# A change to a kernel

A Trainium2 kernel in raw Bass. Each change is traced through the code before it is run; then its result is given, and at the end why.

## The inputs

From the reference program:

~~~python
D_MODEL = 1024
BATCH = 1
SEQ = 1024
DEPTH = 1
CTX_LEN = 256
GRID_W = 64
D_MIX = D_MODEL
GLA_WIDTH = D_MIX // 2
CONV_WIDTH = D_MIX // 4
POOL_WIDTH = D_MIX - GLA_WIDTH - CONV_WIDTH
GLA_HEADS = 4
GLA_DV = GLA_WIDTH // GLA_HEADS
GLA_DK = GLA_DV // 2
GLA_KEY_WIDTH = GLA_HEADS * GLA_DK
GATE_RANK = 16
GATE_TAU = 16.0
CHUNK = 64
CONV_K = 3
CONV_HEADS = 4
POOL_WINDOWS = (2, 4, 8, 16)
POOL_GROUP = POOL_WIDTH // len(POOL_WINDOWS)
D_FF = 4 * D_MODEL
N_MOD = 6
EPS = 1e-6
Q_OFF = 0
K_OFF = Q_OFF + GLA_KEY_WIDTH
V_OFF = K_OFF + GLA_KEY_WIDTH
G_OFF = V_OFF + GLA_WIDTH
R_OFF = G_OFF + 2 * GATE_RANK
CB_OFF = R_OFF + GLA_WIDTH
CC_OFF = CB_OFF + CONV_WIDTH
CH_OFF = CC_OFF + CONV_WIDTH
P_OFF = CH_OFF + CONV_WIDTH
IN_COLS = P_OFF + POOL_WIDTH
kernel_name = 'hybrid_gla_conv_pool_dit_trunk'
_drawn_inputs = setup_inputs
def setup_inputs(seed: int = 0) -> dict:
    key = jax.random.key(seed)
    ks = jax.random.split(key, 20)
    f32 = jnp.float32
    nrm = lambda k, shape, s: jax.random.normal(k, shape, f32) * s
    return {
        'x': nrm(ks[0], (BATCH, SEQ, D_MODEL), 1.0),
        'c': nrm(ks[1], (BATCH, D_MODEL), 1.0),
        'ctx': nrm(ks[2], (BATCH, CTX_LEN, D_MODEL), 1.0),
        'c_ctx': nrm(ks[3], (D_MODEL,), 1.0),
        'w_mod': nrm(ks[4], (DEPTH, D_MODEL, N_MOD * D_MODEL), 0.5 * D_MODEL ** -0.5),
        'b_mod': nrm(ks[5], (DEPTH, N_MOD * D_MODEL), 0.02),
        'norm1_w': 1.0 + nrm(ks[6], (DEPTH, D_MODEL), 0.02),
        'norm2_w': 1.0 + nrm(ks[7], (DEPTH, D_MODEL), 0.02),
        'w_in': nrm(ks[8], (DEPTH, D_MODEL, IN_COLS), D_MODEL ** -0.5),
        'gla_gate_w': nrm(ks[9], (DEPTH, 2, GATE_RANK, GLA_KEY_WIDTH), GATE_RANK ** -0.5),
        'gla_gate_b': jax.random.uniform(ks[10], (DEPTH, 2, GLA_KEY_WIDTH), f32, 1.0, 5.0),
        'gla_norm_w': 1.0 + nrm(ks[11], (DEPTH, GLA_DV), 0.02),
        'conv_w': nrm(ks[12], (DEPTH, CONV_K, CONV_WIDTH), CONV_K ** -0.5),
        'pool_w': nrm(ks[13], (DEPTH, len(POOL_WINDOWS), POOL_GROUP, POOL_GROUP), POOL_GROUP ** -0.5),
        'pool_scale': 1.0 + nrm(ks[14], (DEPTH, POOL_WIDTH), 0.02),
        'w_out': nrm(ks[15], (DEPTH, D_MIX, D_MODEL), D_MIX ** -0.5),
        'w_mlp1': nrm(ks[16], (DEPTH, D_MODEL, D_FF), D_MODEL ** -0.5),
        'w_mlp2': nrm(ks[17], (DEPTH, D_FF, D_MODEL), D_FF ** -0.5),
        'final_norm_w': 1.0 + nrm(ks[18], (D_MODEL,), 0.02),
    }
def setup_inputs(seed=0):
    import zlib
    import numpy as np
    out = dict(_drawn_inputs(seed))
    spreads = {}
    factors = {'norm1_w': 6.302,
     'norm2_w': 41.263,
     'gla_gate_w': 2.749,
     'gla_norm_w': 64.0,
     'pool_scale': 64.0,
     'final_norm_w': 8.427,
     'ctx': 5.58,
     'c_ctx': 8.0,
     'gla_gate_b': 3.481}
    for name, (base, spread) in spreads.items():
        noise = np.random.default_rng([zlib.crc32(name.encode()), seed]).standard_normal(out[name].shape)
        drawn = base * np.exp(spread * noise) if base else spread * noise
        out[name] = __import__('jax').numpy.asarray(drawn.astype(out[name].dtype))
    for name, factor in factors.items():
        out[name] = (out[name] * factor).astype(out[name].dtype)
    return out
~~~

## The kernel

This version passes the check below. Parts that the changes do not touch are left out, as marked.

~~~python
from contextlib import ExitStack
import concourse.bass as bass
from concourse import mybir
F32 = mybir.dt.float32
F32R = mybir.dt.float32r
U8 = mybir.dt.uint8
U32 = mybir.dt.uint32
ALU = mybir.AluOpType
ACT = mybir.ActivationFunctionType
P = 128
D = 1024
KT = D // P
# ... lines 13 to 15 left out
HALF = 512
# ... lines 17 to 29 left out
KIB = 1024
LINE = 256
# ... lines 32 to 46 left out
PARTS = ((ACC_A, 0, 0, True), (ACC_C, 1, 1, True), (ACC_A, 0, 1, False), (ACC_C, 0, 1, False),
# ... lines 48 to 99 left out
MODS_EARLY, MODS_LATE = (0, 2), (1, 3)
IN_GATES = ((0, 1), (2, 3), (4, 5), (6, 7))
MOD_SLOT = {34 + 4 * _i: KT + _i for _i in range(KT)}
NLATE = 2 * KT
for _g, _q in enumerate((36, 68)):
    put(_q // 8, _q % 8, "md", _g)
for _jobs in PLAN.values():
    _jobs.sort(key=lambda job: (job[0] != "O"))
MIX_ORDER = [0, 1, 6, 7, 4, 2, 3, 5]
GROUPS = 4
ROWS = 32 * GROUPS
FILL = (10, 2)
LOW_AT = 3
H_ORDER = (4, 5, 6, 7, 0, 1, 2, 3)
OUT_DVE = (6, 6)
OUT_POOL = tuple(KT - _n for _n in OUT_DVE)
OUT_ORDER = ((0, 1, 2, 6, 3, 7, 4, 5), (0, 1, 2, 3, 6, 4, 7, 5))
BANKED = ("vt", "kt", "kc", "cs", "u", "A", "ns", "pl", "md")
SMALL = [(_name, _j) for _j in range(KT) for _name in ("rows", "turn")]
for _t in range(NPROJ):
    for _s in range(KT):
        SMALL += [job for job in PLAN.get((_t, _s), ()) if job[0] in BANKED]
S_OF = {job: s for s, job in enumerate(SMALL)}
COLS = {}
_at = 0
for _name, _w in (("cc", 2 * KT), ("bmod", 6 * KT), ("n1", KT), ("n2", KT), ("fw", KT), ("gb", 4),
                  ("gnw", 1), ("cw", 6), ("ps", 2), ("eps", 1), ("one", 1),
                  ("ident", P), ("ones", P), ("inv", 2 * SEG), ("maskf", P), ("maskb", P), ("pw", 2 * P)):
    COLS[_name] = (_at, _at + _w)
    _at += _w
NSMALL = _at
NFIRST = COLS["inv"][0]
# ... lines 132 to 138 stand in the diff
            start = cursor[0]
            cursor[0] += (nbytes + 31) // 32 * 32
            assert cursor[0] <= nc.sbuf_usable_end, cursor
            return start
        raw_at, w_hi_at, w_lo_at = area(8 * KIB), area(8 * KIB), area(8 * KIB)
        raw = at("raw", [P, 2, KT, P], F32, raw_at)
        w_hi = at("w_hi", [P, 2, KT, P], F32R, w_hi_at)
        w_lo = at("w_lo", [P, 2, KT, P], F32R, w_lo_at)
        HA = area(64 * KIB)
# ... lines 148 to 159 stand in the diff
        def one_col(name, i, rows=slice(0, P)):
# ... lines 161 to 169 stand in the diff
        wg_parts = at("wg_parts", [P, KT, 4 * RANK], F32R, STATE)
        PM = area(NSEG * PADW)
        pmask = at("pmask", [P, NSEG, PADW], U8, PM)
        wg = at("wg", [P, KT, 32], F32, PM)
        EARLY = area(4 * KIB)
        gw = at("gw", [P, HEADS, P], F32, EARLY)
        gw_parts = at("gw_parts", [P, HEADS, P], F32R, EARLY)
        gmask = at("gmask", [P, NA], U8, EARLY + 2 * KIB)
        a_f = at("a_f", [P, 4, P], F32, EARLY)
        a_b = at("a_b", [P, 4, P], F32, EARLY + 2 * KIB)
        VCT1 = area(2 * KIB)
        vct1 = at("vct1", [P, HEADS * DV], F32, VCT1)
        a_sum = at("a_sum", [P, 4, P], F32, VCT1)
        ZB = area(16 * KIB)
        ZC = area(16 * KIB)
        ZA = area(16 * KIB)
        ZD = area(8 * KIB)
        ZE = area(16 * KIB)
# ... lines 188 to 194 stand in the diff
        squares_c = at("squares_c", [P, KT, NC], F32, ZT + 8 * KIB)
        rs1 = at("rs1", [P, NA], F32, ZF)
# ... lines 197 to 202 stand in the diff
        vtok = at("vtok", [P, TT, HEADS * DV], F32, ZC)
        ku = at("ku", [P, HEADS, N], F32, ZA)
        t1 = at("t1", [P, NA], F32, ZD)
        ktok = at("ktok", [P, 2, TT, P], F32, ZD)
        vtmp = at("vtmp", [P, NA], F32, ZE)
        mbuf = at("mbuf", [P, 2, N], F32, ZE + 8 * KIB)
        vct0 = at("vct0", [P, HEADS * DV], F32, ZE + 5 * KIB)
        ypool = at("ypool", [P, 2, N], F32, ZE)
        yconv = at("yconv", [P, 2, N], F32, ZE + 8 * KIB)
# ... lines 212 to 228 left out
        X = at("X", [P, KT, N], F32, ZB)
        h_hi = [at("h_hi0", [P, KT, HALF], F32R, ZA + 16 * KIB), at("h_hi1", [P, KT, HALF], F32R, HA)]
        h_lo = [at("h_lo0", [P, KT, HALF], F32R, ZB), at("h_lo1", [P, KT, HALF], F32R, HA + 16 * KIB)]
        SUM_AT = {1: HA + 32 * KIB, 2: HA + 48 * KIB, 4: ZA, 6: ZB + 16 * KIB}
# ... lines 233 to 235 left out
        assert nc.sbuf_usable_end - ZG >= 10 * KIB
# ... lines 237 to 240 left out
        hid = [at("hid0", [P, 2, N], F32, ZG), at("hid1", [P, 2, N], F32, w_lo_at)]
        part_sum = at("part_sum", [P, 2, 2, P], F32, ZG + 8 * KIB)
        held = at("held", [P, KP, P], F32, ZG + 8 * KIB)
        sqx = at("sqx", [P, KT, N], F32, HA + 32 * KIB)
        LATE = ZB - 12 * KIB
        assert LATE >= SMALL_AT + NFIRST * 4
        macc_late = at("macc_late", [P, 2, N], F32, LATE + 4 * KIB)
        t_tmp = at("t_tmp", [P, 2, HALF], F32, w_hi_at + 4 * KIB)
# ... lines 249 to 252 left out
        STAGE_AT = {0: w_hi_at, 3: HA, 5: HA + 4 * KIB, 1: HA + 16 * KIB, 2: HA + 20 * KIB, 4: ZA + 40 * KIB, 6: ZA + 44 * KIB}
        stage = [at(f"stage{n}", [P, 2, HALF], F32R, STAGE_AT[n]) for n in range(NPART)]
        T_EVEN = ((ZA, ZA + 4 * KIB), (ZA + 8 * KIB, ZA + 12 * KIB), (HA + 8 * KIB, HA + 12 * KIB),
                  (HA + 24 * KIB, HA + 28 * KIB), (ZB + 16 * KIB, ZB + 20 * KIB), (ZB + 24 * KIB, ZB + 28 * KIB),
                  (w_lo_at, w_lo_at + 4 * KIB))
        T_LAST = {0: HA + 48 * KIB, 3: HA + 52 * KIB, 1: HA + 56 * KIB, 5: HA + 60 * KIB, 2: HA + 32 * KIB,
                  4: HA + 36 * KIB, 6: HA + 40 * KIB}
# ... lines 260 to 262 left out
        XR_AT = {0: ZA + 16 * KIB, 1: ZA + 20 * KIB, 2: ZB, 3: ZB + 4 * KIB, 4: ZA + 24 * KIB, 5: ZA + 28 * KIB,
                 6: ZB + 8 * KIB, 7: ZB + 12 * KIB}
        XR = [at(f"XR{m}", [P, N], F32, XR_AT[m]) for m in range(KT)]
        RAW_AT = (ZA + 56 * KIB, raw_at)
# ... lines 267 to 271 left out
        main = ctx.enter_context(nc.psum_tensor("main", [P, 2, N], F32))
        ob = ctx.enter_context(nc.psum_tensor("ob", [P, N], F32))
        sm = ctx.enter_context(nc.psum_tensor("sm", [P, 2, HALF], F32))
        def sem(name):
            return ctx.enter_context(nc.semaphore(name))
# ... lines 277 to 299 left out
        small_free = [sem("small_free0"), sem("small_free1")]
# ... lines 301 to 326 left out
        mods_late = sem("mods_late")
# ... lines 328 to 409 left out
        def small_freed(s):
            return small_free[s % 2], s // 2 + 1
# ... lines 412 to 471 left out
        def _(sp):
            sp.dma_start(small[:, 0:NFIRST], small_in[:, 0:NFIRST]).then_inc(small_in_done, 16)
# ... lines 474 to 481 left out
            def load_mod(n):
                if n >= 2:
                    sp.wait_ge(mod_taken, n - 1)
                sp.dma_start(mbuf[:, n % 2, :], wm2[MODS_EARLY[n // KT], n % KT]).then_inc(mbuf_loaded[n % 2], 16)
# ... lines 486 to 495 left out
            sp.dma_start(small[:, NFIRST:NSMALL], small_in[:, NFIRST:NSMALL]).then_inc(masks_loaded, 16)
# ... lines 497 to 508 left out
            def load_late(i):
                if i >= 4:
                    sp.wait_ge(late_taken, i - 3)
                sp.dma_start(mbuf_late[:, i % 4, :], wm2[MODS_LATE[i % 2], i // 2]).then_inc(late_loaded[i % 4], 16)
# ... lines 513 to 530 left out
            def load_w1(pair, b, stream):
                for row in range(2):
                    sp.dma_start(raw1[b][:, row, :, :].rearrange("p k c -> p (k c)"),
                                 wstream[bass.ds(stream + row, 1)].rearrange("a p c -> p (a c)")).then_inc(w1_loaded[b], 16)
# ... lines 535 to 627 left out
        def _(pool):
# ... lines 629 to 635 left out
            link(pool.tensor_scalar(hi, wg[:, :, :], 1.0, None, ALU.mult))
            pool.tensor_tensor(lo, wg[:, :, :], hi.bitcast(F32), ALU.subtract).then_inc(wg_split, 1)
            def split(b, n, linked):
                pool.tensor_tensor(w_hi[:, b, :, :], raw[:, b, :, :], ones.unsqueeze(1).broadcast_to([P, KT, P]),
                                   ALU.mult).then_inc(linked, 1)
# ... lines 641 to 643 left out
            def backward_states(h):
# ... lines 645 to 648 left out
                for q in range(NCH - 1):
# ... lines 650 to 652 left out
                    pool.tensor_tensor(scaled_state[DK:P, :], tst[DK:P, h % 2, c, :], decay[DK:P, h, c:c + 1].broadcast_to([DK, DV]),
                                       ALU.mult).then_inc(states_scaled, 1)
# ... lines 655 to 657 left out
            for t in range(NPROJ):
# ... lines 659 to 667 left out
                if t >= 2 and PROJ[t - 2] in ("P0", "P1"):
# ... lines 669 to 672 left out
                    a = COLS["inv"][0] + i * SEG
                    link(pool.tensor_tensor(y, y, small[:, a:a + SEG].unsqueeze(1).broadcast_to([P, NSEG, SEG]), ALU.mult))
# ... lines 675 to 746 left out
            for n, half in enumerate((1, 0)):
                cols = slice(half * HALF, (half + 1) * HALF)
                pool.wait_ge(rs3_copied, n + 1)
                for k in range(OUT_DVE[n], KT):
                    pool.tensor_tensor(XR[k][:, cols], XR[k][:, cols], rs2[:, cols], ALU.mult).then_inc(out_scaled, 1)
        @block.tensor
        def _(pe):
            def of_a(k):
                return a_hi[:, k, :], a_lo[:, k, :]
            def product(bank, slot, parts, order=range(KT), ready=None, after=None):
                for n, k in enumerate(order):
# ... lines 758 to 761 left out
                    for w, x, begin, end in ((w_hi, h, first, False), (w_hi, l, False, False), (w_lo, h, False, last)):
                        for half in range(2):
                            ins = pe.matmul(main[:, bank, half * HALF:(half + 1) * HALF], w[:, slot, k, :],
# ... lines 765 to 768 left out
            def half_product(bank, slot, parts, half, order=range(KT), ready=None, within=None, beside=None):
                for n, k in enumerate(order):
# ... lines 771 to 777 left out
                    for w, x, begin, end in ((w_hi, h, n == 0, False), (w_hi, l, False, False),
                                             (w_lo, h, False, n == KT - 1)):
                        ins = pe.matmul(main[:, bank, half * HALF:(half + 1) * HALF], w[:, slot, k, :],
                                        x[:, half * HALF:(half + 1) * HALF], start=begin, stop=end)
                return ins
            def squares_summed(acc_made, nth, s_out, half):
                pe.wait_ge(acc_made, KT + half)
                cols = slice(half * HALF, (half + 1) * HALF)
                pe.matmul(sm[:, half, :], ones, acc2[:, cols], start=True, stop=False)
                pe.wait_ge(sq_last, 2 * nth + half + 1)
                pe.matmul(sm[:, half, :], ones, sq2[:, cols], start=False, stop=True).then_inc(s_out, 1)
            def context_product(t, m):
                dst = ob[:, (m % 2) * HALF:(m % 2) * HALF + NC]
# ... lines 791 to 799 left out
            def modulation_rows(j):
# ... lines 801 to 804 left out
                for k in range(KT):
                    g = k % GROUPS
                    ins = pe.matmul(sm[32 * g:32 * g + 32, s % 2, 0:2 * P], silu_wide[:, k, :], wmod[j][:, k, :],
                                    start=(k < GROUPS), stop=(k >= KT - GROUPS))
                ins.then_inc(small_done, 1)
            def modulation_turned(j):
                s = S_OF[("turn", j)]
                if s >= 2:
                    pe.wait_ge(*small_freed(s - 2))
                pe.wait_ge(*small_freed(S_OF[("rows", j)]))
                for q in range(2):
                    ins = pe.matmul(sm[:, s % 2, 2 * q:2 * q + 2], mrow[:, j % 2, q * P:(q + 1) * P], fold[0:ROWS, :],
                                    start=True, stop=True)
                ins.then_inc(small_done, 1)
            def keep_busy(count):
                for _ in range(count):
                    pe.matmul(main[:, 0, 0:NFIRST], ones, small[:, 0:NFIRST], start=True, stop=True)
            pe.wait_ge(small_in_done, 16)
            keep_busy(FILL[0])
            pe.wait_ge(c_ready, 1)
            def sums_of(squares, halves, first, last):
                for half in halves:
                    ins = pe.matmul(main[:, 1, half * HALF:(half + 1) * HALF], ones, squares[:, half * HALF:(half + 1) * HALF],
                                    start=first, stop=last)
                return ins
            pe.wait_ge(squares_c_added, 2)
            for q in range(2):
                ins = pe.matmul(ob[:, HALF:HALF + NC], ones, squares_c[:, q, :], start=q == 0, stop=q == 1)
# ... lines 833 to 842 left out
            keep_busy(FILL[1])
# ... lines 844 to 848 left out
            def v_to_tokens(h, i):
# ... lines 850 to 853 left out
                for q in range(4 if i < 2 else 2):
                    ins = pe.transpose(sm[:, b, q * P:(q + 1) * P], vtmp[:, (4 * i + q) * P:(4 * i + q + 1) * P], ident)
                ins.then_inc(small_done, 1)
            def k_to_tokens(h, i):
                b = begin_small(("kt", h, i))
                pe.wait_ge(*main_freed(M_OF[f"K{h // 2}"]))
                for q in range(4):
                    ins = pe.transpose(sm[:, b, q * P:(q + 1) * P], ku[:, h, (4 * i + q) * P:(4 * i + q + 1) * P], ident)
                ins.then_inc(small_done, 1)
            def kc_to_tokens(p):
                b = begin_small(("kc", p))
                pe.wait_ge(*ctx_freed(M_OF[f"K{p}"]))
                for hh in range(2):
                    for q in range(2):
                        ins = pe.transpose(sm[:, b, (2 * hh + q) * P:(2 * hh + q + 1) * P],
                                           kuc[:, 2 * p + hh, q * P:(q + 1) * P], ident)
                ins.then_inc(small_done, 1)
            def context_state(p):
# ... lines 872 to 874 left out
                for hh in range(2):
                    h = 2 * p + hh
                    for q, v in enumerate((vct0, vct1)):
                        ins = pe.matmul(sm[:, b, hh * DV:(hh + 1) * DV], kctok[:, h, q, :], v[:, h * DV:(h + 1) * DV],
                                        start=(q == 0), stop=(q == 1))
                ins.then_inc(small_done, 1)
            def updates(h, n):
# ... lines 882 to 887 left out
                for q in range(4):
                    for r, b in enumerate(banks):
                        rows, c = slice(r * CH, (r + 1) * CH), chunks_of(n + r)[q]
                        ins = pe.matmul(sm[:, b, q * DV:(q + 1) * DV], ktok[rows, h % 2, c // 2, :],
# ... lines 892 to 894 left out
            def scores(h, i, d):
# ... lines 896 to 899 left out
                for q in range(4):
                    for r in range(2):
                        t = slice((8 * i + 2 * q + r) * CH, (8 * i + 2 * q + r + 1) * CH)
                        keys = slice(r * CH, (r + 1) * CH)
                        for e, b in enumerate(banks):
                            rows = slice(e * DK, (e + 1) * DK)
                            ins = pe.matmul(sm[keys, b, q * P + r * CH:q * P + (r + 1) * CH], ku[rows, h, t], qe[rows, h, t],
# ... lines 907 to 909 left out
            def outputs(h, i):
# ... lines 911 to 918 left out
                for q in range(4):
                    t = 4 * i + q
                    for c in range(2):
                        dv = slice(c * CH, (c + 1) * CH)
                        for r in range(2):
                            keys = slice(r * CH, (r + 1) * CH)
                            pe.matmul(ob[dv, chunk_place(2 * t + r)], vtok[keys, t, h * DV + c * CH:h * DV + (c + 1) * CH],
                                      a_sum[keys, q, keys], start=(i == 0 and q == 0), stop=False, skip_group_check=True)
                for n in range(8 * i, 8 * i + 8):
                    for c in range(2):
                        dv = slice(c * CH, (c + 1) * CH)
                        ins = pe.matmul(ob[dv, chunk_place(n)], tst[:, h % 2, n, dv], qe[:, h, n * CH:(n + 1) * CH],
                                        start=False, stop=(i == 1 and n >= NCH - 2), skip_group_check=True)
                ins.then_inc(o_done, 1)
            def head_sums(h, i):
                b = begin_small(("ns", h, i))
                pe.wait_ge(sqo_made, h + 1)
                pe.matmul(sm[:, b, :], ones, sqo[:, i * HALF:(i + 1) * HALF], start=True, stop=True).then_inc(small_done, 1)
            def pool_product(i, half):
# ... lines 938 to 940 left out
                a = COLS["pw"][0] + i * P
                pe.matmul(sm[:, b, :], small[:, a:a + P], ypool[:, i, half * HALF:(half + 1) * HALF],
                          start=True, stop=True).then_inc(small_done, 1)
            def mod_product(g):
                b = begin_small(("md", g))
                pe.wait_ge(mod_taken, KT * (g + 1))
                for j in range(KT):
                    ins = pe.matmul(sm[:, b, j:j + 1], macc[:, j * P:(j + 1) * P], ones[:, 0:1], start=True, stop=True)
# ... lines 949 to 951 left out
            def gate_products(j):
# ... lines 953 to 960 left out
                pe.matmul(ob[:, (m % 2) * HALF:(m % 2) * HALF + NC], gw_parts[:, j, :], zsb[:, N:NA], start=True, stop=True)
                for half in range(2):
                    ins = pe.matmul(main[:, m % 2, half * HALF:(half + 1) * HALF], gw_parts[:, j, :],
                                    zsb[:, half * HALF:(half + 1) * HALF], start=True, stop=True)
                ins.then_inc(tile_done, 1)
            def first_product_of(k, m, rows, parts, first=True, last=True):
                for n, (w, x, c) in enumerate(parts):
                    begin, end = first and k == 0 and n == 0, last and k == KT - 1 and n == len(parts) - 1
                    for half in range(2):
                        pe.matmul(main[rows, m, half * HALF:(half + 1) * HALF], w,
                                  x[:, k, half * HALF:(half + 1) * HALF], start=begin, stop=end)
                    ins = pe.matmul(ob[rows, m * HALF:m * HALF + NC], w, c[:, k, :], start=begin, stop=end)
# ... lines 973 to 977 left out
            def gate_low(k):
                narrow, hi = slice(0, 2 * RANK), wg_parts[:, k, 0:2 * RANK]
                pe.wait_ge(h1_lo, 2 * k + 1)
                for half in range(2):
                    pe.matmul(main[narrow, 0, half * HALF:(half + 1) * HALF], hi,
# ... lines 983 to 985 left out
                ins = pe.matmul(ob[narrow, 0:NC], hi, c_lo[:, k, :], start=False, stop=k == KT - 1, skip_group_check=k == KT - 1)
# ... lines 987 to 1096 left out
            def plain_tile(b):
                if b == 0:
                    pe.wait_ge(mods_late, 2)
# ... lines 1100 to 1188 left out
            def last_sums(n, half):
# ... lines 1190 to 1196 left out
                pe.matmul(bank(2 + n), ones, sqx[:, KT - 1, cols], start=False, stop=True).then_inc(sums3_done, 1)
# ... lines 1198 to 1204 left out
        def _(act):
# ... lines 1206 to 1217 left out
            act.activation(csig[:, :], col("cc"), ACT.Exp, scale=-1.0).then_inc(c_exp, 1)
            act.wait_ge(ctx_loaded, 16)
            def copy_rows(j):
# ... lines 1221 to 1224 left out
                act.activation(mrow[:, j % 2, :], sm[0:ROWS, s % 2, 0:2 * P], ACT.Copy).then_inc(small_free[s % 2], 1)
# ... lines 1226 to 1251 left out
            for k in range(KT):
# ... lines 1253 to 1260 left out
                else:
                    act.wait_ge(x_scaled, k + 3)
                    act.activation(a_hi[:, k, :], xs[:, k, 0:N], ACT.Identity, bias=ab1[:, k, 0:1]).then_inc(h1_hi, 1)
                act.wait_ge(c1_scaled, k // 4 + 1)
                act.activation(c_hi[:, k, :], xs[:, k, N:NA], ACT.Identity, bias=ab1[:, k, 1:2],
                               scale=ab1[:, k, 3:4]).then_inc(c1_hi, 1)
                act.activation(xs[:, k, N:NA], xs[:, k, N:NA], ACT.Identity, bias=ab1[:, k, 1:2],
                               scale=ab1[:, k, 3:4]).then_inc(c1_hi, 1)
# ... lines 1269 to 1277 left out
            def v_to_tokens(h, i):
                s = S_OF[("vt", h, i)]
                act.wait_ge(small_done, s + 1)
                if i < 2:
                    act.activation(vtok[:, 4 * i:4 * i + 4, h * DV:(h + 1) * DV],
                                   sm[:, s % 2, :].rearrange("p (t e) -> p t e", t=4), ACT.Copy).then_inc(small_free[s % 2], 1)
                else:
                    act.activation(vct0[:, h * DV:(h + 1) * DV], sm[:, s % 2, 0:DV], ACT.Copy)
                    act.activation(vct1[:, h * DV:(h + 1) * DV], sm[:, s % 2, DV:2 * DV], ACT.Copy).then_inc(small_free[s % 2], 1)
            def k_to_tokens(h, i):
                s = S_OF[("kt", h, i)]
                act.wait_ge(small_done, s + 1)
                act.activation(ktok[:, h % 2, 4 * i:4 * i + 4, :], sm[:, s % 2, :].rearrange("p (t e) -> p t e", t=4),
                               ACT.Copy).then_inc(small_free[s % 2], 1)
            def kc_to_tokens(p):
                s = S_OF[("kc", p)]
                act.wait_ge(small_done, s + 1)
                act.activation(kctok[:, 2 * p:2 * p + 2, :, :], sm[:, s % 2, :].rearrange("p (h q e) -> p h q e", h=2, q=2),
                               ACT.Copy).then_inc(small_free[s % 2], 1)
            def context_state(p):
                s = S_OF[("cs", p)]
                act.wait_ge(small_done, s + 1)
                act.activation(state[:, 2 * p:2 * p + 2, :], sm[:, s % 2, 0:2 * DV].rearrange("p (h e) -> p h e", h=2),
                               ACT.Copy).then_inc(small_free[s % 2], 1)
            def updates(h, n):
# ... lines 1303 to 1315 left out
                act.activation(tst[DK:P, h % 2, c[a] - 1:c[b - 1]:2, :], src[DK:P, a:b], ACT.Copy).then_inc(small_free[s % 2], 1)
# ... lines 1317 to 1322 left out
            def outputs(h, i):
                if i == 1:
# ... lines 1325 to 1328 left out
                    act.activation(sqo[:, :], ob[:, :], ACT.Square).then_inc(sqo_made, 1)
# ... lines 1330 to 1334 left out
            def pool_product(i, half):
                s = S_OF[("pl", i, half)]
                act.wait_ge(small_done, s + 1)
                act.activation(ypool[:, i, half * HALF:(half + 1) * HALF], sm[:, s % 2, :], ACT.Copy,
                               scale=one_col("ps", i)).then_inc(small_free[s % 2], 1)
# ... lines 1340 to 1342 left out
            def after_g():
# ... lines 1344 to 1346 left out
                act.activation(zsb[0:32, N:NA], ob[0:32, 0:NC], ACT.Copy).then_inc(z_copied, 1)
                act.wait_ge(z_copied, 1)
                act.activation(zsb[64:96, :], zsb[0:32, :].bitcast(F32), ACT.Copy).then_inc(z_copied, 1)
            def v_context_out(h, m):
# ... lines 1351 to 1353 left out
                act.activation(vtmp[:, N:NA], ob[:, (m % 2) * HALF:(m % 2) * HALF + NC], ACT.Copy).then_inc(ctx_free[m % 2], 1)
            def after_v(h, m):
# ... lines 1356 to 1359 left out
                act.activation(vtmp[:, 0:N], main[:, m % 2, :], ACT.Copy).then_inc(main_free[m % 2], 1)
            def gates(j):
                m = M_OF[f"g{j}"]
                act.wait_ge(gate_min, j + 1)
                act.activation(t2[:, 0:N], main[:, m % 2, :], ACT.Abs, bias=one_col("gb", j)).then_inc(main_free[m % 2], 1)
                act.activation(t2[:, N:NA], ob[:, (m % 2) * HALF:(m % 2) * HALF + NC], ACT.Abs,
                               bias=one_col("gb", j)).then_inc(ctx_free[m % 2], 1)
# ... lines 1367 to 1481 left out
            def high(half, k):
                act.wait_ge(h2_scaled, half * KT + H_ORDER.index(k) + 1)
                act.activation(h_hi[half][:, k, :], xg[:, half, k, :], ACT.Identity, bias=mods[:, 1, k:k + 1]).then_inc(hid_hi, 1)
            def first_highs():
                act.wait_ge(mods_late, 1)
# ... lines 1487 to 1548 left out
            def relu_squared(odd, row, half, count, src=None):
                y = hid_block(odd, row, half)
# ... lines 1551 to 1573 left out
            def copy_out(i, odd, n, acc, at, row, half):
                act.wait_ge(hid_prod, i * NPART + (at + 1 - 2 * NPART))
                act.activation(hid_block(odd, row, half), hid_bank(acc, odd), ACT.Copy).then_inc(y_copied, 1)
# ... lines 1577 to 1686 left out
            def scale_out(n, half):
                cols = slice(half * HALF, (half + 1) * HALF)
                for k in range(OUT_DVE[n], KT):
                    act.wait_ge(out_scaled, sum(OUT_POOL[:n]) + k - OUT_DVE[n] + 1)
                    act.activation(XR[k][:, cols], XR[k][:, cols], ACT.Copy, scale=one_col("fw", k)).then_inc(out_made_act, 1)
# ... lines 1692 to 1702 left out
                    square_out(NPROD + read, m, slice(half * HALF, (half + 1) * HALF))
            scale_out(0, 1)
            last_rsqrt(1, 0)
            scale_out(1, 0)
        @block.vector
        def _(dve):
# ... lines 1709 to 1715 stand in the diff
            tt(silu_c[:, :], csig[:, :], col("cc"), ALU.mult)
            dve.wait_ge(wide_cleared, 1)
            tt(silu_wide[:, :, 0:2], csig[:, :].rearrange("p (k v) -> p k v", v=2),
               col("cc").rearrange("p (k v) -> p k v", v=2), ALU.mult)
            link(tt(fold[:, :], ident[:, 0:2], ident[:, 32:34], ALU.add))
            link(tt(fold[:, :], fold[:, :], ident[:, 64:66], ALU.add))
            tt(fold[:, :], fold[:, :], ident[:, 96:98], ALU.add).then_inc(c_ready, 1)
# ... lines 1723 to 1729 stand in the diff
            for q in (4, 2):
                tt(squares_c[:, 0:q, :], squares_c[:, 0:q, :], squares_c[:, q:2 * q, :], ALU.add).then_inc(squares_c_added, 1)
                if q == 4:
                    dve.wait_ge(squares_c_added, 1)
            def scale_context(q):
                part = xs[:, 4 * q:4 * q + 4, N:NA]
                tt(part, part, rs1[:, N:NA].unsqueeze(1).broadcast_to([P, 4, NC]), ALU.mult).then_inc(c1_scaled, 1)
# ... lines 1737 to 1747 left out
            def low1(k):
# ... lines 1749 to 1753 left out
                else:
                    stt(out=a_lo[:, k, :], in0=xs[:, k, 0:N], scalar=ab1[:, k, 0:1], in1=a_hi[:, k, :].bitcast(F32),
# ... lines 1756 to 1758 left out
            def scale1(k):
                stt(out=xs[:, k, 0:N], in0=xs[:, k, 0:N], scalar=ab1[:, k, 2:3], in1=rs1[:, 0:N], op0=ALU.mult,
                    op1=ALU.mult).then_inc(x_scaled, 1)
# ... lines 1762 to 1765 left out
            def copy_rows(j):
                s = S_OF[("rows", j)]
                dve.wait_ge(small_done, s + 1)
                dve.tensor_copy(mrow[:, j % 2, :], sm[0:ROWS, s % 2, 0:2 * P]).then_inc(small_free[s % 2], 1)
            for half in (1, 0):
                cols = slice(half * HALF, (half + 1) * HALF)
                dve.wait_ge(rs1_made, 6 - 2 * half)
                tt(xs[:, 0, cols], xs[:, 0, cols], rs1[:, cols], ALU.mult).then_inc(x_scaled, 1)
# ... lines 1774 to 1777 left out
            ts(square_place(0), xs[:, 0, 0:N], ab1[:, 0, 2:3], ab1[:, 0, 0:1], ALU.mult, ALU.add).then_inc(x_scaled, 1)
# ... lines 1779 to 1794 left out
            dve.tensor_copy(zsb[96:128, 0:N], main[32:64, 0, :])
            dve.tensor_copy(zsb[96:128, N:NA], ob[32:64, 0:NC])
            dve.wait_ge(z_copied, 1)
            tt(zsb[32:64, 0:N], main[0:32, 0, :], zsb[0:32, 0:N].bitcast(F32), ALU.subtract).then_inc(main_free[0], 1)
            tt(zsb[32:64, N:NA], ob[0:32, 0:NC], zsb[0:32, N:NA].bitcast(F32), ALU.subtract).then_inc(ctx_free[0], 1)
            weight_low(1)
            def chain_states(h, part):
# ... lines 1802 to 1805 left out
                for q in range(steps * part, steps * (part + 1)):
                    if q >= 1:
                        dve.wait_ge(states_forward, (NCH - 1) * h + q)
                    stt(out=tst[0:DK, h % 2, q + 1, :], in0=tst[0:DK, h % 2, q, :], scalar=decay[0:DK, h, q:q + 1],
                        in1=tst[0:DK, h % 2, q + 1, :], op0=ALU.mult, op1=ALU.add).then_inc(states_forward, 1)
            def scores(h, i, d):
# ... lines 1812 to 1815 left out
                dve.copy_predicated(dst[:, :, :], col(mask).bitcast(U32).unsqueeze(1).broadcast_to([P, 4, P]),
                                    sm[:, s % 2, :].rearrange("p (t q) -> p t q", t=4)).then_inc(small_free[s % 2], 1)
# ... lines 1818 to 1822 left out
                    dve.wait_ge(a_ready, 2 * h + i + 1)
            def head_sums(h, i):
                if i == 1:
                    dve.wait_ge(rso_made, 2 * (h + 1))
                    tt(y_gla(h).rearrange("p t (r e) -> p t r e", r=2), from_chunks(ob[:, :]), from_chunks(rso[:, :]),
                       ALU.mult).then_inc(y_normed, 1)
                    dve.wait_ge(y_normed, h + 1)
# ... lines 1830 to 1837 stand in the diff
            jobs = {"ch": chain_states, "A": scores, "ns": head_sums, "md": mod_product}
            def gates(j):
                m = M_OF[f"g{j}"]
                dve.wait_ge(tile_done, m + 1)
                ts(t1[:, 0:N], main[:, m % 2, :], one_col("gb", j), 0.0, ALU.add, ALU.min)
                ts(t1[:, N:NA], ob[:, (m % 2) * HALF:(m % 2) * HALF + NC], one_col("gb", j), 0.0, ALU.add,
                   ALU.min).then_inc(gate_min, 1)
# ... lines 1845 to 1850 left out
                link(dve.tensor_tensor_scan(out=t2[:, :], data0=gmask[:, :], data1=t1[:, :], initial=0.0,
                                            op0=ALU.mult, op1=ALU.add))
# ... lines 1853 to 1856 left out
                ts(kuc[f, j, :], t2[f, N:NA], -1.0, t2[f, NA - 1:NA], ALU.mult, ALU.add)
# ... lines 1858 to 1860 left out
            def add_modulation(n):
                g, k = n // KT, n % KT
                dve.wait_ge(mbuf_loaded[n % 2], 16 * (n // 2 + 1))
                if k == 0:
                    if g >= 1:
                        dve.wait_ge(small_done, S_OF[("md", g - 1)] + 1)
                    ins = ts(macc[:, :], mbuf[:, n % 2, :], silu_c[:, 2 * k:2 * k + 1], None, ALU.mult)
                else:
                    dve.wait_ge(mod_taken, n)
                    ins = stt(out=macc[:, :], in0=mbuf[:, n % 2, :], scalar=silu_c[:, 2 * k:2 * k + 1],
                              in1=macc[:, :], op0=ALU.mult, op1=ALU.add)
# ... lines 1872 to 1875 left out
            def after_k(p, m):
                dve.wait_ge(gate_exp, 2 * p + 2)
                for h, rows, place in halves(p):
                    ins = tt(ku[place, h, :], main[rows, m % 2, :], ku[place, h, :], ALU.mult)
                ins.then_inc(main_free[m % 2], 1)
                for h, rows, place in halves(p):
                    ins = tt(kuc[place, h, :], ob[rows, (m % 2) * HALF:(m % 2) * HALF + NC], kuc[place, h, :], ALU.mult)
                ins.then_inc(ctx_free[m % 2], 1)
            def after_q(p, m):
                for h, rows, place in halves(p):
                    ins = stt(out=qe[place, h, :], in0=main[rows, m % 2, :], scalar=float(DK) ** -0.5,
                              in1=qe[place, h, :], op0=ALU.mult, op1=ALU.mult)
                ins.then_inc(main_free[m % 2], 1)
            def after_p(i, m):
# ... lines 1890 to 1893 left out
                link(dve.tensor_tensor_scan(out=cpad[:, :, :].rearrange("p s t -> p (s t)"),
                                            data0=pmask[:, :, :].rearrange("p s t -> p (s t)"),
                                            data1=upad[:, :, :].rearrange("p s t -> p (s t)"), initial=0.0,
                                            op0=ALU.mult, op1=ALU.add))
# ... lines 1898 to 1903 left out
            def after_ch(i, m):
                dve.wait_ge(*main_freed(M_OF[f"CC{i}"]))
                z = zpad[:, :, 1:1 + SEG]
                tt(z, z, main[:, m % 2, :].rearrange("p (s t) -> p s t", t=SEG), ALU.mult).then_inc(main_free[m % 2], 1)
                dve.wait_ge(*main_freed(m))
                y = yconv[:, i, :].rearrange("p (s t) -> p s t", t=SEG)
                link(ts(y, zpad[:, :, 0:SEG], one_col("cw", 3 * i), None, ALU.mult))
                for j in (1, 2):
                    link(stt(out=y, in0=zpad[:, :, j:j + SEG], scalar=one_col("cw", 3 * i + j), in1=y,
                             op0=ALU.mult, op1=ALU.add))
            def after_cb(i, m):
                tt(yconv[:, i, :], main[:, m % 2, :], yconv[:, i, :], ALU.mult).then_inc(main_free[m % 2], 1)
            def log_sigmoid(h):
# ... lines 1917 to 1919 left out
                stt(out=rsig[:, :], in0=main[:, m % 2, :], scalar=0.0, in1=rsig[:, :], op0=ALU.min,
                    op1=ALU.subtract).then_inc(r_min, 1)
            def gated(h):
                m = M_OF[f"R{h}"]
                dve.wait_ge(r_sig, h + 1)
                tt(rsig[:, :], main[:, m % 2, :], rsig[:, :], ALU.mult).then_inc(main_free[m % 2], 1)
                dve.wait_ge(*main_freed(m))
                stt(out=y_gla(h), in0=y_gla(h), scalar=col("gnw"), in1=by_tile(rsig[:, :]), op0=ALU.mult,
                    op1=ALU.mult).then_inc(y_gated, 1)
# ... lines 1929 to 1958 left out
            def add_late(i):
# ... lines 1960 to 1964 left out
                stt(out=macc_late[:, i % 2, :], in0=mbuf_late[:, i % 4, :], scalar=silu_c[:, 2 * (i // 2):2 * (i // 2) + 1],
                    in1=macc_late[:, i % 2, :], op0=ALU.mult, op1=ALU.add).then_inc(late_taken, 1)
# ... lines 1967 to 1970 left out
            def residual(m0, g, acc_made, sq_made, nth, before, between):
                dve.memset(acc2[:, :], 0.0).then_inc(acc_made, 1)
                dve.wait_ge(acc_made, 1)
                def add(i, b):
                    dve.wait_ge(tile_done, i * 2 + (m0 + b + 1))
                    xk = X[:, bass.ds(i * 2 + b, 1), :]
                    stt(out=xk, in0=main[:, 1 - b:2 - b, :], scalar=mods[:, g, bass.ds(i * 2 + b, 1)], in1=xk,
                        op0=ALU.mult, op1=ALU.add).then_inc(main_free[1 - b], 1)
# ... lines 1979 to 1989 left out
                def add_half(k, half, s_out):
                    cols = slice(half * HALF, (half + 1) * HALF)
                    stt(out=X[:, k, cols], in0=main[:, (k + 1) % 2, cols], scalar=mods[:, g, k:k + 1], in1=X[:, k, cols],
                        op0=ALU.mult, op1=ALU.add).then_inc(s_out, 1)
# ... lines 1994 to 2010 left out
            def scale(half, k):
                cols = slice(half * HALF, (half + 1) * HALF)
                dve.wait_ge(xg_made, xg_count(k, half))
                tt(xg[:, half, k, :], xg[:, half, k, :], rs2[:, cols], ALU.mult).then_inc(h2_scaled, 1)
            def low(half, n):
                k = H_ORDER[n]
                if half == 0 and n == 0:
                    dve.wait_ge(x_stored[0], 16)
                dve.wait_ge(hid_hi, half * KT + n + 1)
                stt(out=h_lo[half][:, k, :], in0=xg[:, half, k, :], scalar=mods[:, 1, k:k + 1],
# ... lines 2021 to 2028 stand in the diff
                dve.wait_ge(rs2_made, 1)
                scale(0, H_ORDER[0])
                scale(0, H_ORDER[1])
                low(0, 0)
            def next_blocks():
                late_modulation(1)
# ... lines 2035 to 2074 left out
            def t_made(pair, odd, n, kind=""):
                b11, b12, b21, b22 = (hid_block(odd, row, half) for row in range(2) for half in range(2))
# ... lines 2077 to 2108 left out
            def add_out(i, odd, n, acc, at, row, half):
                dve.wait_ge(hid_prod, i * NPART + (at + 1 - 2 * NPART))
                dve.wait_ge(y_copied, i * 3 + (-3 if n == 1 else -5 if n == 0 else -4))
                y = hid_block(odd, row, half)
                tt(y, y, hid_bank(acc, odd), ALU.add).then_inc(y_added, 1)
            def third_out(i, odd):
# ... lines 2115 to 2117 left out
                stt(out=y, in0=y, scalar=0.0, in1=y, op0=ALU.max, op1=ALU.mult).then_inc(y_squared, 1)
            tt(shift_dif[:, :], mods[:, 1, KP:KT], mods[:, 1, 0:KP], ALU.subtract).then_inc(dif_made, 1)
            tt(h_raw[1][:, :, :], xg[:, 1, 0:KP, :], xg[:, 0, 0:KP, :], ALU.subtract).then_inc(sum_made, 1)
            dve.wait_ge(sum_made, 1)
            sum_raw(2, 1, mods[:, 1, KP:KT], h_raw[1])
# ... lines 2123 to 2127 left out
            sum_raw(6, 0, mods[:, 1, KP:KT], h_raw[2])
# ... lines 2129 to 2208 left out
            def read(c, s, j, pairs=(0, 1)):
                acc, row, half, _ = PARTS[j]
                cols = slice(half * HALF, (half + 1) * HALF)
                at = c * (2 * NPROD) + s * NPROD
                for q in pairs:
                    m = 4 * s + 2 * q + row
# ... lines 2215 to 2217 left out
                    stt(out=XR[m][:, cols], in0=product_bank(s, acc, q), scalar=mods[:, 3, m:m + 1], in1=XR[m][:, cols],
                        op0=ALU.mult, op1=ALU.add).then_inc(x_added, 1)
# ... lines 2220 to 2274 left out
            def scale_out(n, half, blocks):
                cols = slice(half * HALF, (half + 1) * HALF)
                dve.wait_ge(rs3_made, n + 1)
                for k in blocks:
                    stt(out=XR[k][:, cols], in0=bank(4 + n), scalar=one_col("fw", k), in1=XR[k][:, cols], op0=ALU.mult,
                        op1=ALU.mult).then_inc(out_made, 1)
# ... lines 2281 to 2294 left out
def kernel(**inputs):
# ... lines 2296 to 2304 left out
    at = {}
# ... lines 2306 to 2309 left out
        at[name] = start
# ... lines 2311 to 2342 left out
    small = np.zeros((P, NSMALL), np.float32)
# ... lines 2344 to 2360 left out
~~~

## The check

Each version is built for the chip and then run in the instruction-level simulator with its race detector on. The run must end, and the outputs must be finite and agree with the reference within bounds. A version can fail by a data race, a semaphore race, a deadlock, NaN or inf, wrong values, a read of memory that it has not written, or a refusal by the build. The simulator fills memory that was never written with NaN and refuses most reads of bytes that still belong to an earlier tile.

## Change 1, to the kernel above

~~~diff
--- before.py
+++ after.py
@@ -132,7 +132,7 @@
 def hybrid_trunk(nc, wstream, wg_in, wm1, wm2, xt, ct, small_in, gw_in, out):
     ctx = ExitStack()
     with ctx:
-        cursor = [(nc.sbuf_base + 63) // 64 * 64]
+        cursor = [(nc.sbuf_base + LINE - 1) // LINE * LINE]
         def at(name, shape, dt, offset):
             return nc.alloc_sbuf_tensor_at(name, shape, dt, offset=offset)
         def area(nbytes):
@@ -148,12 +148,14 @@
         a_hi = at("a_hi", [P, KT, N], F32R, HA)
         a_lo = at("a_lo", [P, KT, N], F32R, HA + 32 * KIB)
         wmod = [at(f"wmod{j}", [P, KT, 2 * P], F32, HA + (j % 2 * 32 + j // 2 * 8) * KIB) for j in range(KT)]
-        mods = at("mods", [P, 4, KT], F32, area(KT * 16))
         GAIN2 = area(KT * 4)
         gain2 = at("gain2", [P, KT], F32, GAIN2)
         shift_dif = at("shift_dif", [P, KP], F32, GAIN2)
         SMALL_AT = area(NSMALL * 4)
         small = at("small", [P, NSMALL], F32, SMALL_AT)
+        BMOD_AT = SMALL_AT + 4 * COLS["bmod"][0]
+        mods = at("mods", [P, 4, KT], F32, BMOD_AT + 4 * 2 * KT)
+        scale_bias = at("scale_bias", [P, KT], F32, BMOD_AT + 4 * KT)
         def col(name, rows=P):
             a, b = COLS[name]
             return small[0:rows, a:b]
@@ -161,9 +163,6 @@
             return small[rows, COLS[name][0] + i:COLS[name][0] + i + 1]
         ident, ones = col("ident"), col("ones")
         silu_c = at("silu_c", [P, 2 * KT], F32, area(64))
-        AB1 = area(KT * 16)
-        ab1 = at("ab1", [P, KT, 4], F32, AB1)
-        csig = at("csig", [P, 2 * KT], F32, AB1)
         decay = at("decay", [P, HEADS, NCH], F32, area(4 * NCH * 4))
         STATE = area(4 * P * 4)
         state = at("state", [P, HEADS, DV], F32, STATE)
@@ -188,7 +187,7 @@
         ZT = area(16 * KIB)
         ZF = cursor[0]
         assert nc.sbuf_usable_end - ZF >= 18 * KIB, nc.sbuf_usable_end - ZF
-        assert len({place % LINE for place in (raw_at, w_hi_at, w_lo_at, HA, STATE, EARLY, ZB)}) == 1
+        assert {place % LINE for place in (raw_at, w_hi_at, w_lo_at, HA, STATE, EARLY, ZB)} == {0}
         xs = at("xs", [P, KT, NA], F32, ZB)
         squares1 = at("squares1", [P, 6, N], F32, ZA + 8 * KIB)
         squares1_late = at("squares1_late", [P, 2, N], F32, ZT)
@@ -197,6 +196,8 @@
         mrow = at("mrow", [ROWS, 2, 2 * P], F32, ZF + 5 * KIB)
         silu_wide = at("silu_wide", [P, KT, 32], F32, ZE + 9 * KIB)
         fold = at("fold", [P, 2], F32, ZE + 10 * KIB)
+        ab1 = at("ab1", [P, KT, 4], F32, ZE + 7 * KIB)
+        csig = at("csig", [P, 2 * KT], F32, ZE + 10 * KIB + 64)
         c_hi = at("c_hi", [P, KT, NC], F32R, ZT)
         c_lo = at("c_lo", [P, KT, NC], F32R, ZT + 8 * KIB)
         qe = at("qe", [P, HEADS, N], F32, ZB)
@@ -1709,7 +1710,7 @@
             link = chain(dve, dve_chain)
             tt, ts, stt = dve.tensor_tensor, dve.tensor_scalar, dve.scalar_tensor_tensor
             dve.wait_ge(small_in_done, 16)
-            ts(mods[:, 0, :], small[:, COLS["bmod"][0] + KT:COLS["bmod"][0] + 2 * KT], 1.0, None, ALU.add)
+            ts(scale_bias[:, :], scale_bias[:, :], 1.0, None, ALU.add)
             dve.wait_ge(c_exp, 1)
             link(ts(csig[:, :], csig[:, :], 1.0, None, ALU.add))
             link(dve.reciprocal(csig[:, :], csig[:, :]))
@@ -1723,7 +1724,7 @@
             def modulation(k):
                 s = S_OF[("turn", k)]
                 dve.wait_ge(small_done, s + 1)
-                ts(ab1[:, k, 2:4], sm[:, s % 2, 2:4], mods[:, 0, k:k + 1], one_col("n1", k), ALU.add, ALU.mult)
+                ts(ab1[:, k, 2:4], sm[:, s % 2, 2:4], scale_bias[:, k:k + 1], one_col("n1", k), ALU.add, ALU.mult)
                 ts(ab1[:, k, 0:2], sm[:, s % 2, 0:2], one_col("bmod", k), None, ALU.add).then_inc(small_free[s % 2], 1)
                 dve.wait_ge(*ab_ready(k))
             dve.wait_ge(squares_c_made, 1)
@@ -1830,8 +1831,8 @@
             def mod_product(g):
                 s = S_OF[("md", g)]
                 dve.wait_ge(small_done, s + 1)
-                a = COLS["bmod"][0] + (2 + MODS_EARLY[g]) * KT
-                tt(mods[:, MODS_EARLY[g], :], sm[:, s % 2, 0:KT], small[:, a:a + KT], ALU.add).then_inc(small_free[s % 2], 1)
+                row = mods[:, MODS_EARLY[g], :]
+                tt(row, sm[:, s % 2, 0:KT], row, ALU.add).then_inc(small_free[s % 2], 1)
                 dve.wait_ge(*small_freed(s))
                 if MODS_EARLY[g] == 2:
                     link(stt(out=gain2[:, :], in0=mods[:, 2, :], scalar=1.0, in1=col("n2"), op0=ALU.add, op1=ALU.mult))
@@ -2021,8 +2022,8 @@
                     in1=h_hi[half][:, k, :].bitcast(F32), op0=ALU.add, op1=ALU.subtract).then_inc(lo_made, 1)
             def late_modulation(g):
                 dve.wait_ge(late_turned, g + 1)
-                a = COLS["bmod"][0] + (2 + MODS_LATE[g]) * KT
-                tt(mods[:, MODS_LATE[g], :], ob[:, g * HALF:g * HALF + KT], small[:, a:a + KT], ALU.add).then_inc(mods_late, 1)
+                row = mods[:, MODS_LATE[g], :]
+                tt(row, ob[:, g * HALF:g * HALF + KT], row, ALU.add).then_inc(mods_late, 1)
                 dve.wait_ge(mods_late, g + 1)
             def first_blocks():
                 late_modulation(0)
~~~

### Trace

1. The hunks, in diff order.
- The cursor base is rounded to LINE (256) instead of 64.
- `mods` loses its own area and becomes a view at `BMOD_AT + 64` bytes, inside `small`. `scale_bias` is a new view at `BMOD_AT + 32`.
- The `AB1` area with `ab1` and `csig` goes.
- The congruence assert now demands residue 0.
- `ab1` moves to ZE+7 KiB and `csig` to ZE+10 KiB+64.
- The DVE prologue adds 1.0 to `scale_bias` in place; it used to write `mods[:, 0, :]`.
- `modulation` reads `scale_bias`.
- `mod_product` and `late_modulation` add PSUM sums into `mods` rows in place. No semaphore changes.

2. Base and assert. `raw_at`, `w_hi_at`, `w_lo_at` and `HA` are the base plus multiples of 8 KiB, so their residue is 0. Between HA+64 KiB and STATE stand gain2 (32 bytes), `small`, `silu_c` (64) and `decay`. COLS widths up to "inv" are 16+48+8+8+8+4+1+6+2+1+1+128+128 = 359, so NFIRST = 359. With SEG = 64 (GRID_W), NSMALL = 359+128+128+128+256 = 999, which is 3996 bytes, padded to 4000. With NCH = 16 (1024/64), `decay` is 256 bytes. The sum is 32+4000+64+256 = 4352 = 17 x 256, so STATE has residue 0. The old layout made STATE, EARLY and ZB congruent, and the areas after STATE are unchanged, so they stay at 0. The assert holds, provided SEG and NCH are these values, whose definitions are left out.

3. Space. Two areas of 128 bytes disappear and the rounding costs at most 192 bytes more, so ZF does not move up. `LATE >= SMALL_AT + NFIRST * 4` loses 128 bytes: ZB - SMALL_AT = 4000+64+256+2048+PM+4096+2048 = 12512+PM, against 12288+1436 = 13724, so PM must be at least 1212. PM's area is NSEG*PADW bytes. With 16 segments of more than 64 columns, and padded to a multiple of 256 by the congruence of STATE and EARLY, it is at least 1280. The assert holds by at least 68 bytes.

4. Index arithmetic of the views. `bmod` is columns 16 to 64. `scale_bias` covers columns 16+8 = 24 to 32, which is what the old `COLS["bmod"][0] + KT` slice read. `mods` covers columns 32 to 64, and row g starts at 16+(2+g)*8, the old `a` of both products. Rows g = 0 and 2 (early) and 1 and 3 (late) each get their own bias once. `one_col("bmod", k)` reads columns 16 to 24, which nothing writes. Does the old placeholder in row 0 matter? It now lives in `scale_bias`, and row 0 starts as plain bias. The values match.

5. Who writes these bytes first? `sp.dma_start(small[:, 0:NFIRST], small_in[:, 0:NFIRST])` writes columns 0 to 359, and DVE waits `small_in_done` at 16 before the `ts`. The second load starts at column 359 and misses the views. First reads are of written bytes.

6. Who else reads columns 24 to 64? Until now `small` was read only after loading. PE has `keep_busy`:
`pe.matmul(main[:, 0, 0:NFIRST], ones, small[:, 0:NFIRST], start=True, stop=True)`.
Its moving operand is all 359 columns, so bytes 96 to 128 of each partition's `small` row, the `scale_bias` columns, are among them. The PE sequence is `pe.wait_ge(small_in_done, 16)`, `keep_busy(FILL[0])` with FILL[0] = 10, then `pe.wait_ge(c_ready, 1)`.

7. Does anything order those ten reads against the DVE write? DVE does `dve.wait_ge(small_in_done, 16)` and next `ts(scale_bias[:, :], scale_bias[:, :], 1.0, None, ALU.add)`. Both engines are released by the same increment. PE's next wait, on `c_ready`, comes after all ten matmuls, and DVE raises `c_ready` after the write, so that edge runs from DVE to later PE work and not to the ten reads. In the other direction, DVE waits for nothing from PE before the `ts`; the matmuls of `keep_busy` carry no increment at all. The Trainium skill's architecture page says engines run in parallel and synchronize only through semaphores, and calls unsynchronised access to the same memory a hazard. The ten reads and the write overlap in bytes 96 to 128 on 128 partitions with no edge. The result of the matmuls is discarded, but the accesses conflict all the same.

8. The second burst, `keep_busy(FILL[1])`, follows the `c_ready` wait, and the `ts` stands ahead of the DVE instruction that raises `c_ready`. Whether `mods` rows conflict with it: `mod_product` first waits `small_done` past the "md" job, whose PE matmuls are issued after the burst, and the PE page states that matmuls complete in program order. Those writes are ordered. `late_modulation` waits `late_turned`, whose increment line is left out, but it belongs to still later work.

9. The in-place adds. `tt(row, sm[...], row, ALU.add)` has one PSUM and one SBUF input, legal for VectorE, and the output is SBUF at the same addresses and step as its input. The `ts` on `scale_bias` is in place with equal ranges, not a partial overlap. `modulation` reads `scale_bias` after a wait on PE's turn, which itself follows `c_ready`, so the read is well behind the write.

10. `csig` at ZE+10 KiB+64 takes 64 bytes after `fold` (8 bytes) and outside `silu_wide` (ZE+9 to 10 KiB). It lies in `mbuf` slot 0 (ZE+8 to 12 KiB), as `fold` already does; the wait before the first `load_mod` is left out.

11. `ab1` at ZE+7 KiB, 128 bytes, lies past `vct0` (ZE+5 to 7 KiB) and below `mbuf`. It overlaps `ypool[:, 1]` (ZE+4 to 8 KiB), written much later. ZE is ZA+24 KiB, so `squares1` (ZA+8 to ZA+32 KiB) also covers it through slot 5. The order between slot 5's sums and `modulation(0)` hangs on left-out lines, so this remains possible but unproven.

12. Weighing. The layout, indices and values hold. The fault that is certain on every schedule is step 7: the DVE increment of `scale_bias` against PE's first ten `keep_busy` matmuls, unordered right after `small_in_done`. It comes at the very start, ahead of the possible slot 5 conflict, which would be of the same kind. The forecast is a data race reported by the race detector.

Verdict before the run: it fails with a data race (chance of passing: 4 in 100).

### Result

The version read memory that it had not written, or went out of bounds.

~~~text
RuntimeError: Attempt to read data for sbuf tensor scale_bias_66 (id: 23) accessed memory that's potentially conflicting with
  - small_64 (line 137, 
~~~

## Trying a fix

The message, cut after "(line 137,", refuses a read of `scale_bias_66` because its bytes conflict with `small_64`. The change made `scale_bias` a second allocation over `small` columns 24 to 32. The first load writes them as `small`; then `ts(scale_bias[:, :], scale_bias[:, :], ...)` reads them under a name that never wrote them. `mods`, over columns 32 to 64, has the same slip in `mod_product` and `late_modulation`. The repair here keeps one owner, so both become slices of `small`; reading old slices and writing aliases would leave `keep_busy`, as it stands, reading foreign bytes. Step 7's race is separate and remains: ten `keep_busy` matmuls read columns 24 to 32 unordered with that `ts`. Starting them at column 64, where `n1` starts, removes the overlap without a semaphore.

~~~diff
--- before.py
+++ after.py
@@ -154,7 +154,7 @@
         SMALL_AT = area(NSMALL * 4)
         small = at("small", [P, NSMALL], F32, SMALL_AT)
-        BMOD_AT = SMALL_AT + 4 * COLS["bmod"][0]
-        mods = at("mods", [P, 4, KT], F32, BMOD_AT + 4 * 2 * KT)
-        scale_bias = at("scale_bias", [P, KT], F32, BMOD_AT + 4 * KT)
+        BMOD = COLS["bmod"][0]
+        mods = small[:, BMOD + 2 * KT:BMOD + 6 * KT].rearrange("p (g k) -> p g k", k=KT)
+        scale_bias = small[:, BMOD + KT:BMOD + 2 * KT]
         def col(name, rows=P):
             a, b = COLS[name]
@@ -820,5 +820,5 @@
             def keep_busy(count):
                 for _ in range(count):
-                    pe.matmul(main[:, 0, 0:NFIRST], ones, small[:, 0:NFIRST], start=True, stop=True)
+                    pe.matmul(main[:, 0, COLS["n1"][0]:NFIRST], ones, small[:, COLS["n1"][0]:NFIRST], start=True, stop=True)
             pe.wait_ge(small_in_done, 16)
             keep_busy(FILL[0])
~~~

Every read and write of the biases now goes through `small`, and the columns stay 24 to 32 and 32 to 64, so space and values are unchanged. `keep_busy` reads columns 64 to 359, which nothing in the change writes. The new risk is a left-out or register-offset use of `mods` that a slice does not serve. The larger one is `ab1` at ZE+7 KiB, inside `squares1` slot 5, whose order rests on left-out lines. Chance of passing: 70 in 100.

The patched version passed the check.

The run confirms the patch as a whole: the patched version passed the check, though it was not run on a chip. The slices name the same bytes and do the same work, so that hunk only quiets the check; the patch adds no order. The patch was not run without the `keep_busy` hunk, so no run shows its need. It gives up 64 of the filler's 359 columns; `mods` and `scale_bias` stay inside `small`. The forecast rests `ab1` on left-out lines; the run reported no conflict there.

## Why change 1 failed

The deciding rule comes from the check: the simulator refuses most reads of bytes that still belong to another tensor, and `at` makes a tensor of its own even where the bytes are shared. A slice of the tensor that the DMA wrote is not a new owner.

The reads of the bias still take the same columns of `small`, with the same values. A chip has only bytes there, and the DMA's full count precedes the read, so the reported failure itself would harm nothing.

Before the change the bias was read as `small[...]`, and `mods` had its own area, with row 0 written before `modulation` read it.

On a chip. Only the checker objects to this; by the code and the pages no harm to the result on a chip follows (not run).

The trace in hindsight. Step 5 went wrong: "First reads are of written bytes." It checked that the addresses were loaded and not under which name. Step 1 had already called `mods` and `scale_bias` views inside `small`, though the printed `at` lines allocate each as a tensor of its own. Step 9 examined the same operands for legality and order, not for the name, and step 12's "The layout, indices and values hold" repeated the gap.

Steps 6 and 7 hold on the code, but no run reported that race. The refusal came instead, so the data race that step 12 and the verdict forecast was the wrong failure. The patched version has no such overlap: its `keep_busy` reads columns 64 to 359, clear of 24 to 64, and its products are only filler. Step 11's possible overlap is not the cause, as the patched version passed with `ab1` where the change put it.

To carry over. When a change lays a new named tensor over bytes that a DMA fills under another name, check that each byte is written through the new name before it is read through it; if it is not, this simulator refuses most such reads, while a slice of the written tensor is accepted.
